# A change to a kernel

A Trainium2 kernel in Tile. Each change is traced through the code before it is run; then its result is given, and at the end why.

## The inputs

From the reference program:

~~~python
D_MODEL = 1024
BATCH = 1
SEQ = 512
DEPTH = 1
N_Q_HEADS = 8
N_KV_HEADS = 2
GROUP = N_Q_HEADS // N_KV_HEADS
HEAD_DIM = 64
ROT_DIM = HEAD_DIM // 4
ROPE_THETA = 500000.0
WINDOW = 128
ATTN_BLOCK = 128
ATTN_WIDTH = N_Q_HEADS * HEAD_DIM
KV_WIDTH = N_KV_HEADS * HEAD_DIM
HGRN_HEADS = 4
HGRN_KEY_DIM = 128
HGRN_VAL_DIM = 128
HGRN_KEY_WIDTH = HGRN_HEADS * HGRN_KEY_DIM
HGRN_WIDTH = HGRN_HEADS * HGRN_VAL_DIM
HGRN_CHUNK = 64
IN_SIZES = (ATTN_WIDTH, KV_WIDTH, KV_WIDTH,
            HGRN_KEY_WIDTH, HGRN_KEY_WIDTH, HGRN_WIDTH, HGRN_WIDTH,
            D_MODEL, D_MODEL)
IN_WIDTH = sum(IN_SIZES)
N_GROUPS = 4
EXPERTS_PER_GROUP = 8
N_EXPERTS = N_GROUPS * EXPERTS_PER_GROUP
TOP_K = 2
EXPERT_FF = 512
MOE_BLOCK = 128
NORM_EPS = 1e-6
CHUNK = 64
N_LEFT_CHUNKS = 8
BAND = (N_LEFT_CHUNKS + 1) * CHUNK
D_MIX = D_MODEL
D_ATTN = D_MIX // 2
N_HEADS = D_ATTN // HEAD_DIM
D_POOL = D_MIX - D_ATTN
POOL_WINDOWS = (2, 4, 8, 16)
N_POOL_GROUPS = len(POOL_WINDOWS)
def setup_inputs(seed=0):
    out = dict(first_inputs(seed))
    for name, value in second_inputs(seed + 1).items():
        if name != "x":
            out[name + "_2"] = value
    return out
def setup_inputs(seed=0):
    import zlib
    import numpy as np
    out = dict(_drawn_inputs(seed))
    spreads = {}
    factors = {'q_norm_w': 4.597,
     'k_norm_w': 7.335,
     'attn_sinks': 63.709,
     'hgrn_norm_w': 2.784,
     'b_router_group': 3.224,
     'q_norm_2': 7.971,
     'k_norm_2': 7.968}
    for name, (base, spread) in spreads.items():
        noise = np.random.default_rng([zlib.crc32(name.encode()), seed]).standard_normal(out[name].shape)
        drawn = base * np.exp(spread * noise) if base else spread * noise
        out[name] = __import__('jax').numpy.asarray(drawn.astype(out[name].dtype))
    for name, factor in factors.items():
        out[name] = (out[name] * factor).astype(out[name].dtype)
    return out
~~~

## The kernel

This version passes the check below. Parts that the changes do not touch are left out, as marked.

~~~python
from collections import deque
from contextlib import ExitStack
import concourse.bass as bass
import concourse.tile as tile
from concourse import mybir
from concourse._compat import with_exitstack
F32 = mybir.dt.float32
F32R = mybir.dt.float32r
I32 = mybir.dt.int32
U32 = mybir.dt.uint32
AF = mybir.ActivationFunctionType
ALU = mybir.AluOpType
# ... lines 13 to 16 left out
NT = 4
EPS = 1e-6
NEXP = 32
# ... lines 20 to 26 left out
N1, N2, F1, MX, F2, LB, HG, PSC, Q1, K1, Q2, K2, NROW = 0, 8, 16, 24, 32, 40, 48, 49, 53, 54, 55, 56, 57
def f32v(ap):
    return ap.bitcast(F32)
class Load:
    def __init__(self, tag, shape, emit, after=None):
        self.tag, self.shape, self.emit, self.after = tag, shape, emit, after
# ... lines 33 to 39 left out
class K:
# ... lines 41 to 49 left out
        self.bgs = []
        self.npr = {}
    def nm(self, s):
        self.uid += 1
        return f"{s}_{self.uid}"
    def bank(self, i):
        return self.psp.tile([128, 512], F32, tag=f"b{i}", bufs=1, name=self.nm("bank"))
    def ring(self, ids):
        st = {"n": -1}
        def nxt():
            st["n"] += 1
            return self.bank(ids[st["n"] % len(ids)])
        return nxt
    def reg(self, tag, shape, dt, pool=None):
        return (pool or (self.top if tag[0] == "M" else self.base)).tile(shape, dt, tag=tag, name=self.nm(tag))
    def split(self, hi, lo, src, pool=False):
        nc = self.nc
        nc.scalar.copy(out=hi, in_=src)
        (nc.gpsimd if pool else nc.vector).tensor_tensor(out=lo, in0=src, in1=f32v(hi), op=ALU.subtract)
    def newton(self, pool, ms, n, tag, out):
        V = self.nc.vector
# ... lines 71 to 73 left out
        V.tensor_scalar(out=w.bitcast(I32), in0=ms.bitcast(I32), scalar1=1, scalar2=None, op0=ALU.logical_shift_right)
        V.tensor_scalar(out=h, in0=ms, scalar1=-0.5, scalar2=None, op0=ALU.mult)
        yield
        V.tensor_scalar(out=y.bitcast(I32), in0=w.bitcast(I32), scalar1=-1, scalar2=0x5F3759DF,
                        op0=ALU.mult, op1=ALU.add)
        yield
        for _ in range(3):
# ... lines 81 to 96 left out
        while self.loads and self.loads[0].tag not in self.busy:
# ... lines 98 to 101 left out
    def load(self, tag, shape, emit, after=None):
# ... lines 103 to 105 left out
    def free(self, *tags):
        for t in tags:
            self.busy.discard(t)
        self.pump()
    def fill(self):
        self.pump()
        while self.items and sum("mm" in r[0] for r in self.ready) < 4:
            it = self.items[0]
            if "call" in it:
                self.ready.append((self.items.popleft(), None))
                continue
            ld = it["load"]
            if ld.tile is None:
                break
            self.items.popleft()
            raw = it["ap"](ld.tile)
            dims = raw.shape[1:]
            sl = self.sp[:, self.nslot % 4, :, :]
            self.nslot += 1
            hi, lo = sl[:, 0, :], sl[:, 1, :]
            if len(dims) > 1:
                names = "abc"[: len(dims)]
                pat = "p (" + " ".join(names) + ") -> p " + " ".join(names)
                kw = {c: d for c, d in zip(names, dims)}
                hi, lo = hi.rearrange(pat, **kw), lo.rearrange(pat, **kw)
            self.split(hi, lo, raw, pool=it.get("pool", False) and self.nslot % 3 > 0)
            ld.uses -= 1
            if ld.uses == 0:
                self.busy.discard(ld.tag)
                if ld.after:
                    ld.after()
                self.pump()
            self.ready.append((it, sl))
# ... lines 139 to 145 left out
    def advance(self):
        for b in list(self.bgs):
            if next(b, "end") == "end":
                self.bgs.remove(b)
    def until(self, cond):
        n = 0
        while not cond():
            n += 1
            assert n < 2000, "no progress"
            self.advance()
# ... lines 156 to 172 left out
    def ftile(self, load, apfn, act, post, bank, nk=8, guard=None, cols=slice(0, 512), st=None):
        nc = self.nc
        st = {} if st is None else st
# ... lines 176 to 192 left out
    def tok(self, load, apfn, act, tiles, ks, st, post, banks, first=True, last=True, guard=None, W=512):
# ... lines 194 to 233 left out
    def square(self, t, dh):
        self.nc.scalar.activation(out=self.junk, in_=self.x[:, t, 512 * dh:512 * dh + 512], func=AF.Square,
                                  accum_out=self.ss[:, t, dh:dh + 1])
    def rstd_ops(self, y, t):
        V = self.nc.vector
        c = self.base.tile([128, 3], F32, tag=f"nr{t % 2}", name=self.nm("nr"), bufs=2)
        m, w, h = (c[:, i:i + 1] for i in range(3))
        V.tensor_scalar(out=m, in0=self.ss[:, t, 0:1], scalar1=self.ss[:, t, 1:2], scalar2=D * EPS, op0=ALU.add,
                        op1=ALU.add)
        yield
        V.tensor_scalar(out=w.bitcast(I32), in0=m.bitcast(I32), scalar1=1, scalar2=None, op0=ALU.logical_shift_right)
        V.tensor_scalar(out=h, in0=m, scalar1=-0.5 / D, scalar2=None, op0=ALU.mult)
        yield
        V.tensor_scalar(out=y.bitcast(I32), in0=w.bitcast(I32), scalar1=-1, scalar2=0x5F3759DF + (5 << 23),
                        op0=ALU.mult, op1=ALU.add)
        yield
        for _ in range(3):
# ... lines 251 to 254 left out
    def rstd(self, p, *also):
        y = self.base.tile([128, 2], F32, tag="ms", name=self.nm("ms"), bufs=2)
        self.weave(*[self.rstd_ops(y[:, i:i + 1], 2 * p + i) for i in range(2)], *also)
        return y
    def norm(self, p, src, wc, act, banks, key, wait=None, also=()):
        nc, V = self.nc, self.nc.vector
        bank = self.ring(banks[:2])
        self.npr[(key, p)] = 0
        while (wait is not None and not wait()) or (p and self.npr[(key, 0)] < 8):
            yield
        vs = {}
        def turn(kk):
            v = vs[kk] = bank().rearrange("p (a b) -> p a b", a=2)
            for a in range(2):
                k = 2 * kk + a
                for i in range(2):
                    nc.tensor.transpose(v[:, a, 128 * i:128 * i + 128], src(2 * p + i)[:, 128 * k:128 * k + 128],
                                        self.ident)
# ... lines 273 to 275 left out
        for _ in range(3):
            yield
        ps = self.bank(banks[2])
# ... lines 279 to 282 left out
        nc.scalar.copy(out=rb, in_=ps[:, 0:256])
        for kk in range(5):
# ... lines 285 to 297 left out
    def nguard(self, key, p, n=4):
        return lambda g: self.npr.get((key, p), 0) >= min(8, n * g + n)
    def setup(self):
        nc, tc, ctx, a = self.nc, self.tc, self.ctx, self.a
        V = nc.vector
        ctx.enter_context(tc.manual_schedule())
        self.psp = ctx.enter_context(tc.tile_pool(name="psp", bufs=1, space=PSUM))
        b = self.base = ctx.enter_context(tc.tile_pool(name="base", bufs=1))
        self.cp = b.tile([128, P_N], F32, name="cp")
        self.par = b.tile([128, NROW], F32, name="par")
# ... lines 308 to 313 left out
        self.ident = self.cp[:, P_ID:P_ID + 128]
# ... lines 315 to 322 left out
        self.NT = self.reg("NT", [128, 2048], F32)
# ... lines 324 to 331 left out
        nc, V = self.nc, self.nc.vector
        ps = self.bank(5)
        nc.tensor.transpose(ps[:, 0:NROW], self.rows, self.ident[0:NROW, 0:NROW])
        nc.scalar.copy(out=self.par, in_=ps[:, 0:NROW])
    def params2(self):
        nc, V, par = self.nc, self.nc.vector, self.par
# ... lines 338 to 341 left out
        V.tensor_tensor(out=d[:, 0:2], in0=par[:, Q1:Q1 + 2], in1=m.to_broadcast([128, 2]), op=ALU.mult)
        yield
        V.tensor_tensor(out=d[:, 0:2], in0=d[:, 0:2], in1=mc.to_broadcast([128, 2]), op=ALU.add)
        yield
        V.tensor_scalar(out=d[:, 0:1], in0=d[:, 0:1], scalar1=0.125, scalar2=None, op0=ALU.mult)
        yield
        V.tensor_scalar(out=d[:, 2:3], in0=par[:, HG:HG + 1], scalar1=0.5, scalar2=None, op0=ALU.mult)
        yield
        V.tensor_scalar(out=d[:, 3:4], in0=par[:, Q2:Q2 + 1], scalar1=0.125, scalar2=None, op0=ALU.mult)
        yield
        V.tensor_tensor(out=lm, in0=par[:, LB:LB + 4], in1=par[:, LB + 4:LB + 8], op=ALU.max)
        yield
        V.tensor_tensor(out=l0, in0=par[:, LB:LB + 4], in1=lm, op=ALU.subtract)
        yield
        V.tensor_tensor(out=l1, in0=par[:, LB + 4:LB + 8], in1=lm, op=ALU.subtract)
# ... lines 357 to 359 left out
        V.tensor_tensor(out=lm, in0=l0, in1=l1, op=ALU.add)
# ... lines 361 to 363 left out
        V.tensor_tensor(out=lm, in0=l0, in1=lm, op=ALU.mult)
        yield
        V.tensor_scalar(out=l1, in0=lm, scalar1=-0.5, scalar2=0.5, op0=ALU.mult, op1=ALU.add)
        yield
        V.tensor_tensor(out=l0, in0=lm, in1=l1, op=ALU.add)
        yield
    def phase_a(self):
        nc, tc, a = self.nc, self.tc, self.a
        V = nc.vector
# ... lines 373 to 375 left out
        self.sp = self.reg("R5", [128, 4, 2, 512], F32R)
# ... lines 377 to 436 left out
        def tables():
            an, kk = ang[:, 0], ang[:, 1]
# ... lines 439 to 481 left out
        def weights():
# ... lines 483 to 500 left out
        def prep():
            bank = self.ring((2, 3))
            for p in range(2):
                while ev["q"] < 2 * p + 2:
                    yield
                st = pool.tile([128, 2, 10], F32, tag="pst", name=self.nm("pst"), bufs=2)
# ... lines 507 to 517 left out
                tt = slice(2 * p, 2 * p + 2)
# ... lines 519 to 530 left out
                r4 = pool.tile([128, 4, 2, 10, 8], F32, tag="sc", name=self.nm("r4"), bufs=2)
# ... lines 532 to 538 left out
                for jj in range(3):
# ... lines 540 to 545 left out
                    if jj < 2:
                        nc.scalar.mul(out=qT[:, 2 * jj:2 * jj + 2, 256 * p:256 * p + 256], in_=ps,
                                      mul=self.dcol[:, 0:1])
# ... lines 549 to 553 left out
        def attention():
# ... lines 555 to 592 left out
            def turn(i):
                P = hs.pop(i)[0]
                pt = pts[i] = pool.tile([128, 7, 128], F32, tag="pt", name=self.nm("pt"), bufs=2)
                ps = tbank()
                for n in range(4):
                    nc.tensor.transpose(ps[:, n * 128:(n + 1) * 128], P[:, n, 128:256], self.ident)
                nc.scalar.copy(out=pt[:, 0:4, :].rearrange("p a b -> p (a b)"), in_=ps)
                ps = tbank()
                for n in range(1, 4):
                    nc.tensor.transpose(ps[:, (n - 1) * 128:n * 128], P[:, n, 0:128], self.ident)
                V.tensor_copy(pt[:, 4:7, :].rearrange("p a b -> p (a b)"), ps[:, 0:384])
# ... lines 604 to 617 left out
        A = pool.tile([128, 4, 128], F32, name="at")
# ... lines 619 to 644 left out
        def hgrn():
            bank = self.ring((6, 7))
# ... lines 647 to 754 left out
        for p in range(2):
            st, tt = {}, (2 * p, 2 * p + 1)
            self.feed(self.tok(lkv, lambda t, k: t[:, k:k + 2, :], act, tt, list(range(8)), st, kv_post, (0, 1),
                               guard=lambda k, p=p: self.npr.get(("a", p), 0) > k, W=256))
            st = {}
# ... lines 760 to 793 left out
        for _ in range(4):
# ... lines 795 to 808 left out
        def tail():
# ... lines 810 to 814 left out
            self.top = tc.alloc_tile_pool(name="top", bufs=1, reuse_waits="tile")
# ... lines 816 to 827 left out
    def branch2(self, act, lzb, lbh, lwo, ma, zb):
        nc, V, tp = self.nc, self.nc.vector, self.top
# ... lines 830 to 852 left out
        def post(dh):
            def fn(t, ps):
                xv = self.x[:, t, 512 * dh:512 * dh + 512]
# ... lines 856 to 859 left out
        self.xdone = {}
# ... lines 861 to 866 left out
        V, tp = self.nc.vector, self.top
# ... lines 868 to 878 left out
    def router(self):
        nc, tp = self.nc, self.top
        V = nc.vector
# ... lines 882 to 885 left out
        for p in range(2):
            bank = self.ring((0, 1))
            tt = slice(2 * p, 2 * p + 2)
            hT2 = tp.tile([128, 2, 8, 128], F32, tag="xT4", name=self.nm("hnT"))
            lgb = None
            for dh in range(2):
                while self.xdone.get((p, dh), 0) < 2:
                    yield
                late = p and dh
                half = slice(512 * dh, 512 * dh + 512)
# ... lines 896 to 903 left out
                if dh:
                    y = self.rstd(p)
                for i in range(2):
                    t = 2 * p + i
                    self.split(self.hn[0][:, t, half], self.hn[1][:, t, half], self.x[:, t, half], pool=late)
                if not late:
                    yield
                    yield
                if p:
                    lgb = lgb or [self.bank(2)[:, 0:36], self.bank(3)[:, 0:36]]
                elif dh:
                    b2 = self.bank(2)
# ... lines 916 to 923 left out
            V.tensor_copy(self.r2[:, tt, 0], y)
            V.tensor_tensor(out=self.r2[:, tt, 1], in0=y, in1=f32v(self.r2[:, tt, 0]), op=ALU.subtract)
# ... lines 926 to 939 left out
            m8, oh = m8s[:, tt], ohs[p]
# ... lines 941 to 947 left out
            V.tensor_tensor(out=ng, in0=io[:, None, 0:4].to_broadcast([128, 2, 4]),
                            in1=gi[:, :, None].to_broadcast([128, 2, 4]), op=ALU.not_equal)
            lv = LE.rearrange("p t (g j) -> p t g j", g=4)
            V.scalar_tensor_tensor(out=lv, in0=ng[:, :, :, None].to_broadcast([128, 2, 4, 8]), scalar=-1e30, in1=lv,
# ... lines 952 to 955 left out
            V.tensor_tensor(out=oh, in0=io[:, None, None, :].to_broadcast([128, 2, 2, 32]),
                            in1=ei[:, :, :, None].to_broadcast([128, 2, 2, 32]), op=ALU.is_equal)
            V.tensor_tensor(out=self.asg[:, tt, :], in0=oh[:, 0], in1=oh[:, 1], op=ALU.add)
            for _ in range(0 if p else 3):
                yield
            ps = bank()
# ... lines 962 to 968 left out
            V.scalar_tensor_tensor(out=self.pos[:, tt, :].rearrange("p t e -> p (t e)"), in0=ps[:, 0:64], scalar=1.0,
                                   in1=self.asg[:, tt, :].rearrange("p t e -> p (t e)"), op0=ALU.add, op1=ALU.mult)
            self.quad(0, slice(2 * p, 2 * p + 2))
# ... lines 972 to 977 left out
        nm, u2, sg, se, w2 = w12[:, 0], w12[:, 1], w12[:, 2], w12[:, 3], w12[:, 4:6]
        ex = tp.tile([128, NT, 8], F32, tag="LE", name=self.nm("ex"))
        V.tensor_scalar(out=nm, in0=m8s[:, :, 0, 0], scalar1=-1.0, scalar2=None, op0=ALU.mult)
        V.tensor_scalar(out=u2, in0=m8s[:, :, 1, 0], scalar1=-1.0, scalar2=None, op0=ALU.mult)
# ... lines 982 to 988 left out
        V.tensor_tensor(out=w2.rearrange("p c t -> p t c"), in0=ex[:, :, 0:2],
                        in1=se[:, :, None].to_broadcast([128, NT, 2]), op=ALU.mult)
        V.tensor_tensor(out=u2, in0=w2[:, 0, :], in1=w2[:, 1, :], op=ALU.add)
        V.reciprocal(u2, u2)
        V.tensor_tensor(out=u2, in0=u2, in1=sg, op=ALU.mult)
        V.tensor_tensor(out=w2, in0=w2, in1=u2[:, None, :].to_broadcast([128, 2, NT]), op=ALU.mult)
        for p in range(2):
            tt, oh = slice(2 * p, 2 * p + 2), ohs[p]
            V.tensor_tensor(out=oh, in0=oh, in1=w2[:, :, tt, None].to_broadcast([128, 2, 2, 32]), op=ALU.mult)
            V.tensor_tensor(out=self.wt[:, tt, :], in0=oh[:, 0], in1=oh[:, 1], op=ALU.add)
        m1 = self.m1 = self.reg("M1", [128, 3584], F32R)
        self.wt2 = m1[:, 3072:3584].rearrange("p (t q c) -> p t q c", t=NT, c=8)
        wv, w4 = self.wt.rearrange("p t (q c) -> p t q c", c=2), self.wt2
        V.tensor_copy(w4[:, :, :, 6:8], self.cp[:, P_TOK:P_TOK + 4, None, None].to_broadcast([128, NT, 16, 2]))
        V.tensor_copy(w4[:, :, :, 0:2], wv)
        V.tensor_tensor(out=w4[:, :, :, 2:4], in0=wv, in1=f32v(w4[:, :, :, 0:2]), op=ALU.subtract)
        V.tensor_copy(w4[:, :, :, 4:6], f32v(self.r2)[:, :, None, :].to_broadcast([128, NT, 16, 2]))
    def counts(self):
        nc, V = self.nc, self.nc.vector
        ps = self.sm4()
        for m in range(NT):
            nc.tensor.matmul(ps[:, 0:32], self.one, self.asg[:, m, :], start=(m == 0), stop=(m == NT - 1))
        self.cnt = self.top.tile([128, NEXP + 1], I32, name="cnt")
# ... lines 1012 to 1025 stand in the diff
            t = self.slot[tag][:, 2048 * sub:2048 * sub + 2048].rearrange("p (k c) -> p k c", k=4)
            src = self.a[("w_gate_experts", "w_up_experts", "w_down_experts")[kind]][e, half]
            self.nc.sync.dma_start(t.rearrange("p k c -> p (k c)"), src)
            self.xw[i] = t
            self.nload += 1
    def quad(self, q, ns):
        V = self.nc.vector
        n = ns.stop - ns.start
        V.tensor_tensor(out=self.oh[:, ns, :].rearrange("p t (e c) -> p t e c", e=4),
                        in0=self.iota1[:, None, None, :].to_broadcast([128, n, 4, 64]),
                        in1=self.pos[:, ns, 4 * q:4 * q + 4, None].to_broadcast([128, n, 4, 64]), op=ALU.is_equal)
    def gather(self, q, kks=(0, 1, 2, 3), half=None):
        nc, V = self.nc, self.nc.vector
        ns = (0, 1, 2, 3) if half is None else (2 * half, 2 * half + 1)
        if not half and kks[0] == 0:
            self.xT = self.top.tile([128, 8, 256], F32, tag="xT4", name=self.nm("xT"))
        xT = self.xT
        for kk in kks:
            ps = self.sm4()
            for a in range(2):
                k = 2 * kk + a
# ... lines 1047 to 1050 left out
            for a in range(2):
                k = 2 * kk + a
                v = ps[:, 256 * a:256 * a + 256]
                w = self.par[:, N2 + k:N2 + k + 1]
                if half == 1:
                    V.scalar_tensor_tensor(out=xT[:, k, :], in0=v, scalar=w, in1=xT[:, k, :], op0=ALU.mult, op1=ALU.add)
                elif a or half == 0:
                    nc.scalar.mul(out=xT[:, k, :], in_=v, mul=w)
                else:
                    V.tensor_scalar(out=xT[:, k, :], in0=v, scalar1=w, scalar2=None, op0=ALU.mult)
    def moe(self, finish):
        nc, tp = self.nc, self.top
        V = nc.vector
        NS = len(self.SLOTS)
        m1 = self.m1
        OHT = [m1[:, 512 * i:512 * i + 512] for i in range(2)]
        yh, yl = m1[:, 1024:2048], m1[:, 2048:3072]
        acc, pr = self.ring((0, 1, 2, 3)), self.ring((4, 5, 6, 7))
        self.sm4 = pr
        last = NEXP // 2 - 1
        def proj(xT, i, between=None):
            ps = acc()
            for j in (0, 2):
                if between and j:
                    between()
                for k in range(2 * j, 2 * j + 4):
                    for e in range(2):
                        nc.tensor.matmul(ps[64 * e:64 * e + 64, :], xT[:, k, 64 * e:64 * e + 64],
# ... lines 1079 to 1081 left out
        def products(p, n, d, bank):
            ps = bank()
            o = OHT[p % 2][:, 128 * n:128 * n + 128]
            nc.tensor.matmul(ps, o, yh[:, 512 * d:512 * d + 512], start=True, stop=False)
            nc.tensor.matmul(ps, o, yl[:, 512 * d:512 * d + 512], start=False, stop=True)
            return ps
        def add(n, d, ps):
            xv = self.x[:, n, 512 * d:512 * d + 512]
            V.tensor_tensor(out=xv, in0=xv, in1=ps, op=ALU.add)
        def combine(p, ds):
            for d in ds:
                for n in range(4):
                    add(n, d, products(p, n, d, pr))
        def rows():
            wq = tp.tile([128, 2, 2], F32, tag="ws", name=self.nm("ws"), bufs=2)
            at = tp.tile([128, 2, 4], F32, tag="at4", name=self.nm("at4"), bufs=2)
# ... lines 1098 to 1106 left out
            for i in range(2):
                r = slice(64 * i, 64 * i + 64)
                V.tensor_tensor(out=wq[r, 0, :], in0=w4[r, :, i], in1=w4[r, :, 2 + i], op=ALU.add)
            V.tensor_tensor(out=wq[:, 0, :], in0=wq[:, 0, :], in1=wq[:, 1, :], op=ALU.mult)
            V.tensor_tensor(out=at, in0=w4[:, :, 6:7].to_broadcast([128, 2, 4]),
                            in1=self.cp[:, None, P_OFF:P_OFF + 4].to_broadcast([128, 2, 4]), op=ALU.subtract)
            return wq, at
        def places(at):
            for i in range(2):
                V.tensor_tensor(out=OHT[i].rearrange("p (n t) -> p n t", n=4),
                                in0=self.cp[:, None, P_IOTA:P_IOTA + 128].to_broadcast([128, 4, 128]),
                                in1=at[:, i, :, None].to_broadcast([128, 4, 128]), op=ALU.is_equal)
        self.rq = 0
        tail = self.ring((4, 5, 6, 7, 2))
        for p in range(last + 1):
            q, odd = divmod(p, 2)
# ... lines 1123 to 1128 stand in the diff
                wq, at = rows()
# ... lines 1130 to 1139 stand in the diff
                combine(p - 1, (0,))
            ps = acc()
            for k in range(4):
                nc.tensor.transpose(ps[:, 128 * k:128 * k + 128], sg[:, 128 * k:128 * k + 128], self.ident)
            nc.scalar.copy(out=sg, in_=ps)
            hT = sg.rearrange("p (k s) -> p k s", k=4)
            if odd and p < last:
                combine(p - 1, (0,))
            for d in range(2):
                if d and p < last:
                    if p:
                        combine(p - 1, (1,))
                    if odd:
                        self.gather(q + 1, (1, 2, 3))
                        nxt = rows()
                ps = acc()
                for k in range(4):
# ... lines 1157 to 1162 stand in the diff
                self.expert_loads(12 * p + 10 + 2 * d + NS)
                self.split(yh[:, 512 * d:512 * d + 512], yl[:, 512 * d:512 * d + 512], ps)
            if not odd:
# ... lines 1166 to 1190 stand in the diff
        acc, sm = self.ring((1, 2, 3)), self.ring((4, 5, 6, 7))
        def block(e, off):
            pe = tp.tile([128, 2, 4], F32, tag="ope", name=self.nm("ope"))
            we = tp.tile([128, 4, 2], F32, tag="owe", name=self.nm("owe"))
            V.tensor_copy(pe[:, 0, :, None], self.pos[:, :, bass.ds(e, 1)])
            V.tensor_copy(we[:, :, 0:1], self.wt[:, :, bass.ds(e, 1)])
            V.tensor_tensor(out=we[:, :, 1:2], in0=f32v(self.r2[:, :, 0:1]), in1=f32v(self.r2[:, :, 1:2]), op=ALU.add)
# ... lines 1198 to 1209 stand in the diff
                ps = sm()
                for j in range(4):
                    k = 4 * h + j
                    v = ps[:, 128 * j:128 * j + 128]
                    for n in range(4):
# ... lines 1215 to 1217 left out
                    V.tensor_scalar(out=xT[:, k, :], in0=v, scalar1=self.par[:, N2 + k:N2 + k + 1], scalar2=None,
# ... lines 1219 to 1223 left out
            V.tensor_copy(ws, ps[:, 0:2])
            V.tensor_tensor(out=ws[:, 0:1], in0=ws[:, 0:1], in1=ws[:, 1:2], op=ALU.mult)
            ps = sm()
            for n in range(4):
                nc.tensor.transpose(ps[:, 128 * n:128 * n + 128], f32v(oh[:, n, :]), self.ident)
# ... lines 1229 to 1239 stand in the diff
            ps = sm()
            for k in range(4):
                nc.tensor.transpose(ps[:, 128 * k:128 * k + 128], sg[:, 128 * k:128 * k + 128], self.ident)
            V.tensor_copy(sg, ps)
            hT = sg.rearrange("p (k s) -> p k s", k=4)
            for d in range(2):
                nc.sync.dma_start(wd.rearrange("p k c -> p (k c)"), a[names[2]][bass.ds(e, 1), d].rearrange(
# ... lines 1247 to 1250 left out
                self.split(yh[:, 512 * d:512 * d + 512], yl[:, 512 * d:512 * d + 512], ps)
            for n in range(4):
                for d in range(2):
                    ps = acc()
                    o = oht[:, 128 * n:128 * n + 128]
                    nc.tensor.matmul(ps, o, yh[:, 512 * d:512 * d + 512], start=True, stop=False)
                    nc.tensor.matmul(ps, o, yl[:, 512 * d:512 * d + 512], start=False, stop=True)
                    xv = self.x[:, n, 512 * d:512 * d + 512]
                    V.tensor_tensor(out=xv, in0=xv, in1=ps, op=ALU.add)
        top = nc.values_load(self.cnt[0:1, NEXP:NEXP + 1], min_val=0, max_val=S)
        with tc.If(top > CAP):
            with tc.For_i(0, NEXP, 1) as e:
                c = nc.values_load(self.cnt[0:1, bass.ds(e, 1)], min_val=0, max_val=S)
# ... lines 1264 to 1266 left out
    def ffn_plan(self, pre, raws, key, then):
        nc, a, tc = self.nc, self.a, self.tc
        V = nc.vector
# ... lines 1270 to 1284 left out
        halves = ((0, 12), (12, 10))
        gl, dls = {}, {}
        for f0, n in halves:
            for f2 in range(f0 // 2, (f0 + n) // 2):
                gl[f2] = gul(f2)
# ... lines 1290 to 1299 stand in the diff
            def fn(ps):
                t = sgs.pop(f)
                V.tensor_tensor(out=t, in0=t, in1=ps, op=ALU.mult)
                hs[f] = self.fp.tile([128, 2, S], F32R, tag="h", name=self.nm("h"), bufs=14)
                self.split(hs[f][:, 0, :], hs[f][:, 1, :], t)
            return fn
# ... lines 1306 to 1312 stand in the diff
        sts = [{} for _ in range(4)]
        for p in range(2):
            items = [gu(f, i, sts[2 * f + i], slice(256 * p, 256 * p + 256), self.nguard(key, p), post=(p == 1))
                     for f in range(2) for i in range(2)]
            for g in range(2):
                self.feed([it[g] for it in items])
# ... lines 1319 to 1325 stand in the diff
            return fn
        class H:
            def __init__(s, q):
                s.q = q
            def __getitem__(s, ix):
                return hs[ix[1]][:, s.q, ix[2]]
        ha = (H(0), H(1))
        for f0, n in halves:
            for f in range(max(2, f0), f0 + n):
                self.feed(gu(f, 0) + gu(f, 1))
# ... lines 1336 to 1338 left out
            for dh in range(2):
                for tiles, banks in ((((0, 1, 2, 3), (4, 5, 6, 7) if dh else (0, 1, 2, 3)),) if not (fin and dh) else
                                     (((0, 1), (4, 5)), ((2, 3), (6, 7)))):
                    st = {}
                    for b in range(2):
                        k0 = f0 + b * n // 2
                        self.feed(self.tok(dls[(f0, dh, b)], lambda t, k, k0=k0: t[:, k - k0, :], ha, tiles,
                                           list(range(k0, k0 + n // 2)), st, dpost(dh, fin), banks,
                                           first=(b == 0), last=(b == 1)))
# ... lines 1348 to 1353 left out
    def mixer_plan(self, then):
        nc, a, tc = self.nc, self.a, self.tc
        V = nc.vector
        w_in = a["w_in_2"][0].rearrange("(k p) c -> p k c", p=128)
        act = (Ref(), Ref())
        def sec(tag, s, after=None):
            return self.load(tag, [128, 8, 512],
                             lambda t: nc.sync.dma_start(t, w_in[:, :, 512 * s:512 * s + 512]), after=after)
        def half(tag, h):
# ... lines 1363 to 1367 left out
        def products():
            for r, t in zip(cat, ("R3", "R4")):
                r.t = self.reg(t, [128, 8, 512], F32R)
            self.busy.update(("R3", "R4"))
        cat = (Ref(), Ref())
        lqk = [half("R7", 0)]
        lv = sec("R3", 2, after=products)
        lqk.append(half("R6", 1))
        lu = sec("R7", 3)
        wo = a["w_out_2"][0].rearrange("(k p) c -> p k c", p=128)
        lo = [self.load(("R6", "R7")[dh], [128, 8, 512], lambda t, dh=dh: nc.sync.dma_start(
# ... lines 1379 to 1382 left out
        def tb():
            turnb["n"] += 1
            return self.bank(turnb["ids"][turnb["n"] % len(turnb["ids"])])
        def start():
            pool = self.mp = tc.alloc_tile_pool(name="mx", bufs=1, reuse_waits="tile")
# ... lines 1388 to 1393 left out
            nc.sync.dma_start(far, bass.AP(tensor=ext.tensor, offset=ext.offset, ap=[[0, 128], [383, 8]]))
            m["T"] = pool.tile([128, 8, 256], F32, name="relT")
            hk = m["hk"] = pool.tile([128, 8, 256], F32, name="hk", tag="qT")
            nc.sync.dma_start(hk, bass.AP(tensor=ext.tensor, offset=ext.offset, ap=[[1, 128], [383, 8], [1, 256]]))
            m["kT"] = pool.tile([128, 4, S], F32, name="kT2")
            self.busy.add("R4")
            self.bgs += [pooling(), attention(), prep(), bias()]
        self.call(start)
        def bias():
            bank = self.ring((7,))
            while done["n"].get(("k", 0), 0) < 2:
                yield
            for i in range(4):
                ps = bank()
                nc.tensor.matmul(ps, m["cb"][:, B_FLIP:B_FLIP + 128],
                                 m["hk"][:, 2 * i:2 * i + 2, :].rearrange("p a b -> p (a b)"), start=True, stop=True)
                nc.scalar.copy(out=m["T"][:, 2 * i:2 * i + 2, :].rearrange("p a b -> p (a b)"), in_=ps)
# ... lines 1411 to 1415 left out
        TAG = {("q", 0): "ta", ("k", 0): "tb", ("v", 0): "tc", ("v", 1): "td",
               ("u", 0): "ta", ("u", 1): "tb"}
        def keep(nme, h=None):
            def post(t, ps):
                key = (nme, t // 2 if h is None else h)
                if key in (("q", 1), ("k", 1)):
                    c0 = 1024 * (nme == "k")
                    m[key] = self.NT[:, c0:c0 + 1024].rearrange("p (t c) -> p t c", t=4)
                elif key not in m:
                    m[key] = self.mp.tile([128, 2, 512] if h is None else [128, NT, 256], F32, tag=TAG[key],
                                          name=self.nm(nme))
                nc.scalar.copy(out=m[key][:, t % 2 if h is None else t, :], in_=ps)
                done["n"][key] = done["n"].get(key, 0) + 1
# ... lines 1429 to 1431 left out
        def prep():
            cols = (self.dcol[:, 3:4], self.par[:, K2:K2 + 1])
            bank = self.ring((6, 7))
            for h in range(2):
                for p in range(2):
# ... lines 1437 to 1439 left out
                    st = self.mp.tile([128, 2, 8], F32, tag="pst", name=self.nm("pst"), bufs=2)
# ... lines 1441 to 1458 left out
                    for i in range(2):
# ... lines 1460 to 1464 left out
                        nc.scalar.mul(out=m[("qT", "kT")[i]][:, 2 * h:2 * h + 2, 256 * p:256 * p + 256], in_=ps,
                                      mul=cols[i])
# ... lines 1467 to 1469 left out
        def attention():
# ... lines 1471 to 1518 left out
            def turn(i, part):
                if not part:
                    pts[i] = pool.tile([128, 1280], F32, tag="pt", name=self.nm("pt"), bufs=2)
                P, pt = hd[i][0], pts[i]
                for grp, o0, w in ([([(1, 1), (2, 1), (3, 1), (3, 3)], 512, 512), ([(2, 2), (3, 2)], 1024, 256)],
                                   [([(0, 0), (1, 0), (2, 0), (3, 0)], 0, 512)])[part]:
                    ps = tb()
                    for z, (n, kb) in enumerate(grp):
                        nc.tensor.transpose(ps[:, 128 * z:128 * z + 128],
                                            P[:, OFF[n] + 128 * kb:OFF[n] + 128 * kb + 128], self.ident)
                    (V.tensor_copy if o0 == 512 else nc.scalar.copy)(out=pt[:, o0:o0 + w], in_=ps[:, 0:w])
# ... lines 1530 to 1538 left out
            for i in range(8):
# ... lines 1540 to 1547 left out
                if i:
                    turn(i - 1, 0)
                yield
                exps(i, (3,))
                if i:
                    turn(i - 1, 1)
# ... lines 1554 to 1558 left out
                if i and i % 2 == 0:
                    while min(done["n"].get(("v", p), 0) for p in range(2)) < 2:
# ... lines 1561 to 1565 left out
            turn(7, 0)
            yield
            turn(7, 1)
# ... lines 1569 to 1571 left out
        def pooling():
            cb = m["cb"]
            pds = (self.spare, self.junk)
            def means(g):
# ... lines 1576 to 1587 left out
                nc.scalar.copy(out=pds[g % 2], in_=ps)
            def mapped(g):
                ps = tb()
                nc.tensor.matmul(ps, m["pw"][:, g, :], pds[g % 2], start=True, stop=True)
                sc = self.par[:, PSC + g:PSC + g + 1]
                nc.scalar.mul(out=cat[0][:, 4 + g, :], in_=ps, mul=sc)
                V.scalar_tensor_tensor(out=cat[1][:, 4 + g, :], in0=ps, scalar=sc, in1=f32v(cat[0][:, 4 + g, :]),
                                       op0=ALU.mult, op1=ALU.subtract)
                done["pool"] = g
            for h in range(2):
                while done["n"].get(("u", h), 0) < 4:
# ... lines 1599 to 1608 left out
        def qk(h, p):
            for i, nme, banks in ((0, "q", (2 + 2 * p, 3 + 2 * p)), (1, "k", (4 - 2 * p, 5 - 2 * p))):
                self.feed(self.tok(lqk[h], lambda t, k, i=i: t[:, i, k:k + 2, :], act, (2 * p, 2 * p + 1), k8,
                                   {}, keep(nme, h), (0, 1) if h else banks, W=256, guard=None if h else lambda k: self.npr.get(("m", p), 0) > k))
# ... lines 1613 to 1624 left out
        def res(dh):
            def post(t, ps):
                xv = self.x[:, t, 512 * dh:512 * dh + 512]
                V.tensor_tensor(out=xv, in0=xv, in1=ps, op=ALU.add)
                self.square(t, dh)
                self.xdone[(t // 2, dh)] = self.xdone.get((t // 2, dh), 0) + 1
            return post
        self.call(then)
        sts = [[{} for _ in range(2)] for _ in range(2)]
        def out(p, dh, ks, banks, free, **kw):
            def guard(k):
                return free() and (done["pool"] >= k - 4 if k >= 4 else done["attn"] >= k)
            self.feed(self.tok(lo[dh], ap, cat, (2 * p, 2 * p + 1), ks, sts[p][dh], res(dh), banks, guard=guard, **kw))
        most, scored = [4, 5, 0, 1, 6, 7, 2], lambda: len(turnb["ids"]) == 2
        out(0, 0, most, (0, 1), lambda: True, last=False)
        out(0, 1, most, (5, 6), scored, last=False)
        out(1, 0, [4, 5], (7, 4), scored, last=False)
# ... lines 1642 to 1645 left out
        def end():
            self.end_phase(self.mp, "mx")
            self.free("R3", "R4")
        self.call(end)
        return act
# ... lines 1651 to 1656 stand in the diff
        nc.sync.dma_start(gain, self.a["final_norm_2"].to_broadcast([128, D]))
        o = self.reg("R0", [128, NT, D], F32)
        def gained(t, dh, eng):
            c = slice(512 * dh, 512 * dh + 512)
            eng.tensor_tensor(out=o[:, t, c], in0=self.x[:, t, c], in1=gain[:, c], op=ALU.mult)
        while self.xdone.get((1, 0), 0) < 2:
# ... lines 1663 to 1667 left out
        for p in range(2):
            while self.xdone.get((p, 1), 0) < 2:
# ... lines 1670 to 1675 left out
            y = self.rstd(p)
            for i in range(2):
# ... lines 1678 to 1681 left out
                else:
                    V.tensor_scalar(out=o[:, t, 0:512], in0=o[:, t, 0:512], scalar1=y[:, i:i + 1], scalar2=None,
                                    op0=ALU.mult)
                    nc.scalar.mul(out=o[:, t, 512:1024], in_=o[:, t, 512:1024], mul=y[:, i:i + 1])
                nc.sync.dma_start(out[0, t * 128:(t + 1) * 128, :], o[:, t, :])
            yield
    def second_block(self, out):
        def begin(act):
            for i in range(2):
                act[i].t = self.reg(f"R{i}", [128, 8, 512], F32R)
        def enter(plan, wc, key):
            def then():
# ... lines 1694 to 1700 stand in the diff
            self.bgs.append(self.final(out))
        to_ffn2 = enter(lambda: self.ffn_plan("ffn2", ("R6", "R7", "R3", "R4"), "f2", to_final), F2, "f2")
# ... lines 1703 to 1722 stand in the diff
def constants():
    import numpy as np
    f = np.float32
    p = np.zeros((128, P_N), f)
    i = np.arange(128)
# ... lines 1728 to 1749 left out
    for g, w in enumerate((2, 4, 8, 16)):
# ... lines 1751 to 1755 left out
        tt = np.arange(16)[None]
        b[:, B_PREV + 16 * g:B_PREV + 16 * g + 16] = (tt + 128 - i[:, None] < w) / f(w)
# ... lines 1758 to 1761 left out
def tile_fused(ctx: ExitStack, tc: tile.TileContext, a: dict, out: bass.AP, dbg=None):
# ... lines 1763 to 1771 left out
def host_arrays(inputs):
# ... lines 1773 to 1775 left out
    for n in ("w_gate_experts", "w_up_experts"):
        arrays[n] = np.ascontiguousarray(g[n][0].reshape(NEXP, 2, 4, 128, 512).transpose(0, 1, 3, 2, 4)).reshape(
            NEXP, 2, 128, 2048)
    arrays["w_down_experts"] = np.ascontiguousarray(
        g["w_down_experts"][0].reshape(NEXP, 4, 128, 2, 512).transpose(0, 3, 2, 1, 4)).reshape(NEXP, 2, 128, 2048)
# ... lines 1781 to 1810 left out
~~~

## The check

Each version is built for the chip and then run in the instruction-level simulator with its race detector on. The run must end, and the outputs must be finite and agree with the reference within bounds. A version can fail by a data race, a semaphore race, a deadlock, NaN or inf, wrong values, a read of memory that it has not written, or a refusal by the build. The simulator fills memory that was never written with NaN and refuses most reads of bytes that still belong to an earlier tile. Tile gives a tile its slot at its first write; tiles of one tag take their slots in the order in which the code first writes them, while other ready work may be reordered; a deadlock over slots is found when the kernel is built. The race detector takes semaphore waits and drains, with what follows from them, as order. Queue order serves between TensorE's matmuls and transposes, except in the row-tile case below; on another engine it does not order a compute instruction's write after an earlier compute instruction's read, whatever the distance. It also counts as data races, when nothing orders them, two engines on one PSUM bank and 32-partition quadrant, reads included; two matmuls from different row tiles of one tiling mode into one bank and quadrant; and two Pool instructions in which different Q7 cores both read or both write the same 16 partitions, the cores being counted from each operand's start partition. A wait on an engine's compute instruction covers its earlier compute instructions. Most reads of SBUF or PSUM bytes last written under another tensor's name are refused, padding included.

## Change 1, to the kernel above

~~~diff
--- before.py
+++ after.py
@@ -1012,14 +1012,19 @@
         V.tensor_copy(self.cnt[:, 0:NEXP], ps[:, 0:32])
         V.tensor_reduce(out=self.cnt[:, NEXP:NEXP + 1], in_=ps[:, 0:32], axis=AX.X, op=ALU.max)
     SLOTS = [(t, h) for t in ("R3", "R4", "M2", "NT", "R6", "R7", "R5", "M0") for h in range(1 if t == "NT" else 2)]
+    LAST = 6 * NEXP - 12
+    ENDS = (("R4", 0, -13), ("R4", 1, -12), ("M2", 0, -11), ("M2", 1, -10), ("NT", 0, -9), ("R6", 0, -8), ("R6", 1, -7),
+            ("R7", 0, -6), ("R7", 1, -5), ("M0", 0, -2), ("M0", 1, -1), ("R6", 0, 5))
     def expert_loads(self, upto):
         if not hasattr(self, "xw"):
             self.xw, self.nload, self.slot = {}, 0, {}
         while self.nload < min(upto, 6 * NEXP):
             i = self.nload
+            if i >= self.LAST and upto < self.LAST + self.ENDS[i - self.LAST][2] + 1 + len(self.SLOTS):
+                break
             p, r = divmod(i, 12)
             kind, half, e = r // 4, r // 2 % 2, 2 * p + r % 2
-            tag, sub = self.SLOTS[i % len(self.SLOTS)]
+            tag, sub = self.SLOTS[i % len(self.SLOTS)] if i < self.LAST else self.ENDS[i - self.LAST][:2]
             self.busy.add(tag)
             if tag not in self.slot:
                 self.slot[tag] = self.reg(tag, [128, 2048 if tag == "NT" else 4096], F32)
@@ -1123,6 +1128,8 @@
             if odd and p < last:
                 self.quad(q + 1, slice(0, 4))
             xT = self.xT[:, :, 128 * odd:128 * odd + 128]
+            if p == last:
+                finish("weights")
             G = proj(xT, 12 * p)
             if not p:
                 self.counts()
@@ -1130,10 +1137,12 @@
             sg = tp.tile([128, 512], F32, tag="sg", name=self.nm("sg"))
             nc.scalar.activation(out=sg, in_=G, func=AF.Silu, scale=wq[:, 1, odd:odd + 1])
             if p == last:
-                self.overflow()
-                finish(0)
+                self.free("R4")
             U = proj(xT, 12 * p + 4, (lambda: combine(p - 1, (0, 1))) if p == last else None)
             V.scalar_tensor_tensor(out=sg, in0=sg, scalar=wq[:, 0, odd:odd + 1], in1=U, op0=ALU.mult, op1=ALU.mult)
+            if p == last:
+                self.overflow(OHT[(last - 1) % 2], yh, yl)
+                finish("act")
             if odd and p < last:
                 self.gather(q + 1, (0,))
             elif p and p < last:
@@ -1157,6 +1166,7 @@
                     if p == last and d and k == 2:
                         for n in range(2):
                             add(n, 0, products(last, n, 0, tail))
+                        self.xdone[(0, 0)] = 2
                     for i in range(2):
                         nc.tensor.matmul(ps[64 * i:64 * i + 64, :], hT[:, k, 64 * i:64 * i + 64],
                                          self.xw[12 * p + 8 + 2 * d + i][:, k, :], start=(k == 0), stop=(k == 3))
@@ -1166,25 +1176,31 @@
                 places(at)
             elif p < last:
                 wq, at = nxt
-        finish(1)
-        for half in range(2):
-            nd = [(n, d) for d in range(0 if half else 1, 2) for n in (2 * half, 2 * half + 1)]
-            ps = [products(last, n, d, tail) for n, d in nd]
-            if half:
-                self.fill()
-                for _ in range(5):
-                    self.advance()
-            if not half:
-                for n in range(2):
-                    self.square(n, 0)
-            for (n, d), q in zip(nd, ps):
-                add(n, d, q)
+        ps = {}
+        def last_products(nd):
+            for n, d in nd:
+                ps[(n, d)] = products(last, n, d, tail)
+        def last_adds(nd):
+            for n, d in nd:
+                add(n, d, ps[(n, d)])
+        finish("stream")
+        self.advance()
+        late, rest = ((2, 0), (3, 0)), ((0, 1), (1, 1), (2, 1), (3, 1))
+        last_products(late)
+        last_adds(late)
+        last_products(rest)
+        self.advance()
+        self.advance()
+        last_adds(rest)
+        for n in range(2):
+            self.xdone[(n, 0)] = self.xdone[(n, 1)] = 2
+        for n in range(2):
+            for d in range(2):
                 self.square(n, d)
-            finish(2 + half)
         if self.dbg:
             self.dbg("x3", self.x)
         self.top.release()
-    def overflow(self):
+    def overflow(self, oht, yh, yl):
         nc, tc, tp, a = self.nc, self.tc, self.top, self.a
         V = nc.vector
         names = ("w_gate_experts", "w_up_experts", "w_down_experts")
@@ -1198,12 +1214,10 @@
             V.tensor_scalar(out=pe[:, 1, :], in0=pe[:, 0, :], scalar1=-float(off + 64), scalar2=None, op0=ALU.add)
             V.tensor_scalar(out=pe[:, 0, :], in0=pe[:, 0, :], scalar1=-float(off), scalar2=None, op0=ALU.add)
             oh = self.oh[:, :, 0:128]
-            r3 = self.reg("R3", [128, 4096], F32R)
-            oht, yh, yl = r3[:, 0:512], r3[:, 1024:2048], r3[:, 2048:3072]
             for i in range(2):
                 V.tensor_tensor(out=oh[:, :, 64 * i:64 * i + 64], in0=self.iota1[:, None, :].to_broadcast([128, 4, 64]),
                                 in1=pe[:, i, :, None].to_broadcast([128, 4, 64]), op=ALU.is_equal)
-            r4 = self.reg("R4", [128, 4096], F32)
+            r4 = self.reg("M2", [128, 4096], F32)
             xt4, wd = r4[:, 0:2048], r4[:, 2048:4096].rearrange("p (k c) -> p k c", k=4)
             xT = xt4[:, 0:1024].rearrange("p (k s) -> p k s", k=8)
             for h in range(2):
@@ -1229,11 +1243,12 @@
             nc.scalar.copy(out=oht, in_=ps)
             gu = [acc(), acc()]
             for i in range(2):
-                w = self.reg("M0", [128, 8, 512], F32)
-                nc.sync.dma_start(w.rearrange("p (h k) f -> p h (k f)", h=2),
-                                  a[names[i]][bass.ds(e, 1)].rearrange("o h p c -> p (o h) c"))
-                for k in range(8):
-                    nc.tensor.matmul(gu[i], xT[:, k, :], w[:, k, :], start=(k == 0), stop=(k == 7))
+                for h in range(2):
+                    w = self.reg("NT", [128, 4, 512], F32)
+                    nc.sync.dma_start(w.rearrange("p k c -> p (k c)"), a[names[i]][bass.ds(e, 1), h].rearrange(
+                        "o p c -> p (o c)"))
+                    for k in range(4):
+                        nc.tensor.matmul(gu[i], xT[:, 4 * h + k, :], w[:, k, :], start=(h + k == 0), stop=(h + k == 4))
             sg = xt4[:, 1024:1536]
             nc.scalar.activation(out=sg, in_=gu[0], func=AF.Silu, scale=ws[:, 1:2])
             V.scalar_tensor_tensor(out=sg, in0=sg, scalar=ws[:, 0:1], in1=gu[1], op0=ALU.mult, op1=ALU.mult)
@@ -1290,10 +1305,14 @@
             for dh in range(2):
                 for b in range(2):
                     dls[(f0, dh, b)] = dl(f0 + b * n // 2, n // 2, dh)
+        hr = {}
         def gpost(f):
             def fn(ps):
+                hr["t"] = self.hr
                 t = self.fp.tile([128, S], F32, tag="sg", name=self.nm("sg"), bufs=2)
-                nc.scalar.activation(out=t, in_=ps, func=AF.Silu)
+                self.until(lambda: self.rows_done == 2)
+                V.tensor_tensor(out=t, in0=ps, in1=self.NT[:, 1024:1536], op=ALU.mult)
+                nc.scalar.activation(out=t, in_=t, func=AF.Silu)
                 sgs[f] = t
             return fn
         def upost(f):
@@ -1306,7 +1325,7 @@
         def pool():
             self.fp = tc.alloc_tile_pool(name=pre, bufs=1, reuse_waits="tile")
         self.call(pool)
-        bank = self.ring((2, 3, 4, 5, 6, 7, 0, 1))
+        bank = self.ring((3, 7, 2, 4, 5, 6, 0, 1) if key == "f1" else (2, 3, 4, 5, 6, 7, 0, 1))
         def gu(f, i, st=None, cols=slice(0, 512), guard=None, post=True):
             return self.ftile(gl[f // 2], lambda t, g: t[:, i, 4 * g:4 * g + 4, 128 * (f % 2):128 * (f % 2) + 128], act,
                               (upost(f) if i else gpost(f)) if post else None, bank, guard=guard, cols=cols, st=st)
@@ -1319,7 +1338,7 @@
         def dpost(dh, fin):
             def fn(t, ps):
                 xv = self.x[:, t, 512 * dh:512 * dh + 512]
-                V.scalar_tensor_tensor(out=xv, in0=ps, scalar=0.5, in1=xv, op0=ALU.mult, op1=ALU.add)
+                V.scalar_tensor_tensor(out=xv, in0=ps, scalar=hr["t"][:, t:t + 1], in1=xv, op0=ALU.mult, op1=ALU.add)
                 if fin:
                     self.square(t, dh)
                     self.xdone[(t // 2, dh)] = self.xdone.get((t // 2, dh), 0) + 1
@@ -1651,6 +1670,56 @@
     def xnorm(self, p, wc, act, key):
         return self.norm(p, lambda t: self.x[:, t, :], wc, act, (0, 1, 6 if p else 3), key,
                          wait=lambda: self.xdone.get((p, 1), 0) == 2)
+    def xsplit(self, p, wc, act, key):
+        nc, V = self.nc, self.nc.vector
+        bank = self.ring((0, 1))
+        tt = slice(256 * p, 256 * p + 256)
+        self.npr[(key, p)] = 0
+        if not p:
+            self.hr = self.base.tile([128, 4], F32, tag="hr", name=self.nm("hr"), bufs=2)
+            self.rows_done = 0
+        vs = {}
+        def turn(kk):
+            v = vs[kk] = bank().rearrange("p (a b) -> p a b", a=2)
+            for a in range(2):
+                k = 2 * kk + a
+                for i in range(2):
+                    nc.tensor.transpose(v[:, a, 128 * i:128 * i + 128],
+                                        self.x[:, 2 * p + i, 128 * k:128 * k + 128], self.ident)
+        def parts(kk):
+            for a in range(2):
+                k = 2 * kk + a
+                nc.scalar.mul(out=act[0][:, k, tt], in_=vs[kk][:, a, :], mul=self.par[:, wc + k:wc + k + 1])
+            for a in range(2):
+                k = 2 * kk + a
+                V.scalar_tensor_tensor(out=act[1][:, k, tt], in0=vs[kk][:, a, :], scalar=self.par[:, wc + k:wc + k + 1],
+                                       in1=f32v(act[0][:, k, tt]), op0=ALU.mult, op1=ALU.subtract)
+            self.npr[(key, p)] = 2 * kk + 2
+        for dh in range(2):
+            while self.xdone.get((p, dh), 0) < 2 or (p and self.npr[(key, 0)] < 8):
+                yield
+            if dh and not p:
+                yield
+            turn(2 * dh)
+            turn(2 * dh + 1)
+            yield
+            for i in range(2):
+                parts(2 * dh + i)
+                yield
+        if key == "f1" and p:
+            for n in range(2, 4):
+                for d in range(2):
+                    self.square(n, d)
+        y = self.rstd(p)
+        V.tensor_scalar(out=self.hr[:, 2 * p:2 * p + 2], in0=y, scalar1=0.5, scalar2=None, op0=ALU.mult)
+        for _ in range(3):
+            yield
+        ps = self.bank(1)
+        for i in range(2):
+            nc.tensor.matmul(ps[:, 128 * i:128 * i + 128], y[:, i:i + 1].to_broadcast([128, 128]), self.ident,
+                             start=True, stop=True)
+        nc.scalar.copy(out=self.NT[:, 1024 + 256 * p:1280 + 256 * p], in_=ps[:, 0:256])
+        self.rows_done += 1
     def final(self, out):
         nc, V = self.nc, self.nc.vector
         gain = self.reg("R1", [128, D], F32)
@@ -1694,7 +1763,7 @@
                 self.xdone = {}
                 act = plan()
                 begin(act)
-                self.bgs += [self.xnorm(p, wc, act, key) for p in range(2)]
+                self.bgs += [(self.xnorm if key == "m" else self.xsplit)(p, wc, act, key) for p in range(2)]
             return then
         def to_final():
             self.xdone = {}
@@ -1703,20 +1772,19 @@
         to_mixer = enter(lambda: self.mixer_plan(to_ffn2), MX, "m")
         st = {}
         def finish(stage):
-            if stage == 0:
+            if stage == "weights":
+                self.xdone = {}
                 st["act"] = self.ffn_plan("ffn1", ("R3", "R4", "R6", "R7"), "f1", to_mixer)
-                self.free("R3", "R4")
-            elif stage == 1:
-                self.free("R6", "R7")
+                self.sp = self.reg("R5", [128, 4, 2, 512], F32R)
+                self.free("R3")
+            elif stage == "act":
                 self.NT = self.reg("NT", [128, 2048], F32)
                 self.spare = self.NT[:, 1536:2048]
                 begin(st["act"])
-                self.sp = self.reg("R5", [128, 4, 2, 512], F32R)
-                self.xdone = {}
-                self.bgs += [self.xnorm(p, F1, st["act"], "f1") for p in range(2)]
+                self.fill()
             else:
-                self.xdone[(stage - 2, 1)] = 2
-                self.advance()
+                self.free("R6", "R7")
+                self.bgs += [self.xsplit(p, F1, st["act"], "f1") for p in range(2)]
         self.moe(finish)
         self.run()
         self.drain()
~~~

### Trace

1. Hunks, in order.
 - `LAST`/`ENDS`: the last 12 expert loads (180 to 191) get fixed slots R4, M2, NT, R6, R7, M0, then R6 again, plus a break on `upto`.
 - `moe`, p == last: `finish("weights")` before G, `free("R4")` after G's Silu, `overflow` moved behind U, then `finish("act")`.
 - d = 1, k = 2: `xdone[(0,0)] = 2`.
 - Tail: products on ring (4,5,6,7,2), three `advance()` calls, adds, squares of tiles 0 and 1.
 - `overflow`: oht/yh/yl are slices of M1, r4 is in M2, gate/up weights go through NT in halves.
 - `gpost`: waits for `rows_done == 2`, multiplies by NT[:, 1024:1536], then Silu. `dpost`: scalar is `hr[:, t:t+1]`. The ffn1 ring starts at 3, 7.
 - `xsplit`: new generator, banks 0 and 1, tile `hr`, NT rows.
 - `enter`/`finish`: `xsplit` for f1 and f2; staged frees.

2. Do the fixed slots match the old owners? `SLOTS` has 7*2+1 = 15 entries and 180 % 15 = 0. Load 167 is residue 2, (R4,0), which is ENDS[0] with -13. Loads 171 (NT, residue 6), 172/173 (R6), 174/175 (R7) and 178/179 (M0, 13/14) match -9, -8/-7, -6/-5 and -2/-1. Load 191 takes (R6,0) from 185 and needs upto >= 180+5+1+15 = 201. The printed call `expert_loads(12 * p + 10 + 2 * d + NS)` gives 205 at d = 0, so load 191 precedes its use at d = 1 (188+2+1 = 191). The calls in `proj` are left out. The gate agrees with consumption.

3. Are R3 and R5 idle at `finish("weights")`? R3 last holds 165/166, read in p = 13. R5 holds 176/177, read in p = 14's down product. No entry of `ENDS` names either. R4 holds 180/181, read by G, and `free("R4")` stands after G. R6/R7 hold 185 to 188 and 191, and are freed only at "stream", after the last down product. Idle each time.

4. Does `overflow` destroy live data? It writes OHT[(15-1)%2] = OHT[0], yh and yl. Their last readers are in `combine(14)`, run inside U's `between`. Pair 15 uses OHT[1], and its yh/yl are written later. M2 (182/183) was read by G, NT (184) by U. `sg` and `hn` stay, since `begin` makes R0/R1 only in "act", after `overflow`. In the split product `start=(h + k == 0)` holds once, and `stop=(h + k == 4)` holds only at h = 1, k = 3. The source `[1,128,2048]` becomes `[128,2048]`, which fits NT. Nothing is lost.

5. Does the arithmetic survive unnormalised activations? With act = x*w, the gate gets rstd from NT before Silu, U stays unscaled, and `dpost` multiplies by 0.5*rstd per token. NT: y broadcast as the stationary operand against the identity gives y[c,i] in column 128i+c, on all rows. Column t = 2p+i of `hr` matches. The `tensor_tensor` has one PSUM input, which VectorE allows. Every `hr` column is written before rows_done is 2. Squares of tiles 2 and 3 are emitted in `xsplit` p = 1 before its `rstd`. The values hold.

6. Tail banks: tail calls give 4, 5 (n = 0,1, d = 0), 6, 7 (late), then 2, 4, 5, 6. Each earlier product on them is added first; bank 6's by `last_adds(late)`. Banks 0 and 1 are only for `xsplit`, and the first four ffn1 outputs take 3, 7, 2, 4. No overlap there.

7. Now the banks inside `xsplit`. p = 0 and p = 1 run in one `bgs` list, p = 0 first, one `next` each per `advance`. Both use ring (0,1), and `ps = self.bank(1)` is on the same bank, where `norm` took a separate third one (3 or 6). Can `ps` arrive while the other generator's bank 1 is unread? By hand for f1:
 - A1: p0 turn 0, 1. A2: parts 0. A3: parts 1. A4: the extra yield. A5: turn 2, 3. A6: parts 2.
 - A7: p0 parts 3, npr = 8. p1 then finds xdone(1,0) = 2 and npr(f1,0) = 8, and emits turn 0 (bank 0) and turn 1 (bank 1).
 - A8: p0 rstd, first yield. p1 parts 0.
 - A9: second yield. p1 parts 1.
 - A10: third yield. p1 turn 2 (bank 0), turn 3 (bank 1).
 - A11: p0 resumes: `ps = self.bank(1)`, two matmuls, `nc.scalar.copy(out=self.NT[...], in_=ps[:, 0:256])`. Only then p1 parts 2.
 - A12: p1 parts 3, which reads turn 3's bank 1.

8. Does a line shift this? The yield under `if dh and not p` delays p0 before npr reaches 8, and p1 starts off that same npr, so the distance stays four advances. `rstd` is a plain call, and all xdone entries are 2 before A4. `until` and the guards only call `advance`, which moves both together. For f1 the meeting is fixed.

9. What follows: bank tags have `bufs=1`. The ps matmul must wait until turn 3's tile is released, so for `nc.scalar.mul` and the VectorE op of parts 3. Under `tc.manual_schedule()`, read as keeping written order, the NT copy is ahead of those muls on ScalarE. That queue is strict FIFO, as the Trainium skill's PSUM page states. The copy waits for the matmul, the matmul for the muls, the muls for the copy: a cycle. Only if the builder may move parts 3 ahead of the blocked copy does it open. The hand-placed yields and the old third bank suggest written order counts.

10. Remaining places. f2: p1 may start later, depending on the outs in lines left out. `rows_done` left at 2 from f1 is harmless, because the f2 guard needs npr(f2,·), set only after p0's reset. NT[1024:1536] in the mixer is the k half, consumed by `prep` before the outs finish. `hr` adds only a few bytes.

11. Weighing: loads, overflow, values and tail close. One fault stands, the bank 1 request at A11 between turn 3 and parts 3, met on the first `xsplit` pair. It would most likely be a slot deadlock found at build. The doubt is the freedom of the scheduler.

Verdict before the run: it deadlocks (chance of passing: 38 in 100).

### Result

The version deadlocked.

~~~text
DeadlockException: Deadlock detected!
Tile R3_754_7333 (needed by I-7334, InstDMACopy from kernel.py::1294) is waiting for a slot of tag 'R3' of pool 'base' (bufs=1); all of that tag's slots are held by R3_605_6106.
Tile bank_750_7235 (needed by I-7236, InstMatmult from kernel.py::1719) is waiting for a slot of tag 'b1' of pool 'psp' (bufs=1); all of that tag's slots are held by bank_749_7216.
If the tiles on a line above must be live at the same time, raise bufs= for their tag or give some of them another tag.
  line 1875, in kernel: with _tile.TileContext(nc) as tc:
~~~

## Trying a fix

Steps 7 and 9 found this fault: bank_749_7216 is p = 1's turn 3, and bank_750_7235, needed by I-7236, is p = 0's `ps`. The R3_754_7333 wait, behind R3_605_6106, is likely downstream. Ordering p = 1 after `rows_done` separates them wherever p = 1 starts.

~~~diff
--- before.py
+++ after.py
@@ -1697,5 +1697,5 @@
             self.npr[(key, p)] = 2 * kk + 2
         for dh in range(2):
-            while self.xdone.get((p, dh), 0) < 2 or (p and self.npr[(key, 0)] < 8):
+            while self.xdone.get((p, dh), 0) < 2 or (p and not self.rows_done):
                 yield
             if dh and not p:
~~~

Generator p = 0 resets `rows_done` first and raises it only after its bank 1 copy is written, so p = 1 opens banks 0 and 1 after that, in f1 and f2 alike. Its own `ps` follows its own `parts`. No bank or space is added. The R3 wait should vanish with the blocked queues. Remaining risk lies in left-out mixer banks, load order and faults that the deadlock hid. Chance of passing: 73 in 100.

The patched version passed the check.

The pass confirms that ordering p = 1 after `rows_done` opens the cycle, and that the R3 wait was a follower. It cures the fault with more order than needed: p = 1's first turns lose their overlap with p = 0's `rstd` and broadcast. Another place to mend is `ps = self.bank(1)`, by a third bank. That bank must be none that an early ffn output may hold while `gpost` waits for `rows_done == 2`. Bank 3, which `norm` took for p = 0, is the first of the ffn1 ring and so is a risk. The mixer's left-out banks were guesswork in the forecast; the patched version was not run on a chip.

## Why change 1 failed

A slot of a `bufs=1` tag passes on only when its holder's last read is done, so that read must not stand behind work that needs the new tile. The slot rule comes from `bank` and the message, and ScalarE's strict FIFO from the Trainium skill's PSUM page. Before the change, `norm` took its broadcast tile from `banks[2]`, outside its turn ring `banks[:2]`.

On a chip. The build stops while the instructions are being ordered, so no program exists and nothing reaches a chip.

The trace in hindsight. Steps 7 to 9 decided it, and their recount of A1 to A11 holds. Also recounted: 180 % 15 = 0, load 167 at residue 2, the limits 201 and 205, and load 191 as the last one used.

The doubt in step 9, whether the builder may "move parts 3 ahead of the blocked copy", is settled for this build: it did not. That step's reading of manual scheduling was a guess until the message. Step 10 on the mixer's use of NT and on f2 rested on left-out lines; the patched version passed with both in place.

To carry over. When two interleaved generators take tiles of the same single-slot PSUM tags, count the turns by advance. Check that the previous holder's last read does not stand, in its own engine's queue, behind an instruction that depends on the new tile, directly or through other engines.
